# A change to a kernel

A Trainium2 kernel in raw Bass. Each change is traced through the code before it is run; then its result is given, and at the end why.

## The inputs

From the reference program:

~~~python
D_MODEL = 2048
BATCH = 1
SEQ = 256
DEPTH = 1
DEC_BATCH = 8
DEC_SEQ = 1
PAST_LEN = 2048
PAGE_SIZE = 128
HEAD_DIM = 128
N_HEADS = D_MODEL // HEAD_DIM
N_HEADS_SB = N_HEADS // 4
N_HEADS_MEM = 4
N_HEADS_DIL = N_HEADS - N_HEADS_SB - N_HEADS_MEM
W_DIL = N_HEADS_DIL * HEAD_DIM
W_SB = N_HEADS_SB * HEAD_DIM
W_MEM = N_HEADS_MEM * HEAD_DIM
PROJ_W = 3 * W_DIL + 3 * W_SB + W_MEM
DIL_PATTERNS = ((128, 1), (512, 4), (2048, 16))
WIN_MAX = max(w for w, _ in DIL_PATTERNS)
N_MEM = 256
D_FF = ((8 * D_MODEL // 3 + 255) // 256) * 256
ROPE_THETA = 10000.0
RMS_EPS = 1e-6
HALF_STEP = 0.5
Q_BLOCK = 128
ATTN_SCALE = HEAD_DIM ** -0.5
SB_BIAS_INIT = -6.0
POOL_NUM, POOL_DEN = 5, 4
kernel_name = 'hymba_dilated_stickbreak_memory_decoder_step'
~~~

The reference program's inputs, by name, type and shape:

~~~text
x_prompt: float32 [1, 256, 2048]
x_sample: float32 [8, 1, 2048]
mem_prompt: float32 [1, 256, 2048]
cache_win_k: float32 [1, 8, 2048, 8, 128]
cache_win_v: float32 [1, 8, 2048, 8, 128]
cache_sb_k: float32 [1, 160, 128, 4, 128]
cache_sb_v: float32 [1, 160, 128, 4, 128]
cache_mem_k: float32 [1, 8, 256, 4, 128]
cache_mem_v: float32 [1, 8, 256, 4, 128]
page_table: int32 [8, 16]
g_ffn1_pre: float32 [1, 2048]
w_ffn1_gu: float32 [1, 2048, 11264]
w_ffn1_down: float32 [1, 5632, 2048]
g_ffn1_post: float32 [1, 2048]
g_mix_pre: float32 [1, 2048]
w_in: float32 [1, 2048, 5120]
sb_bias: float32 [1, 4]
g_mem: float32 [1, 2048]
w_mem_kv: float32 [1, 2048, 1024]
g_out_a: float32 [1, 1024]
g_out_b: float32 [1, 512]
g_out_m: float32 [1, 512]
w_out: float32 [1, 2048, 2048]
g_mix_post: float32 [1, 2048]
g_ffn2_pre: float32 [1, 2048]
w_ffn2_gu: float32 [1, 2048, 11264]
w_ffn2_down: float32 [1, 5632, 2048]
g_ffn2_post: float32 [1, 2048]
~~~

## The kernel

This version passes the check below. Parts that the changes do not touch are left out, as marked.

~~~python
from contextlib import ExitStack
import numpy as np
import concourse.bass as bass
from concourse import mybir
F32 = mybir.dt.float32
F32R = mybir.dt.float32r
I32 = mybir.dt.int32
ACT = mybir.ActivationFunctionType
ALU = mybir.AluOpType
AX = mybir.AxisListType
P = 128
D_MODEL = 2048
SEQ = 256
DEC = 8
TOK = SEQ + DEC
# ... lines 16 to 18 left out
PAST = 2048
PAGE = 128
PAGES = PAST // PAGE
HD = 128
H_WIN, H_SB, H_MEM = 8, 4, 4
HEADS = H_WIN + H_SB + H_MEM
W_WIN, W_SB, W_MEM = H_WIN * HD, H_SB * HD, H_MEM * HD
N_MEM = 256
# ... lines 27 to 31 left out
AHEAD = 3
# ... lines 33 to 36 left out
CH_FFN2 = CH_OUT + 16
CH_END = CH_FFN2 + 12 * FF_STEPS
G_MEM, G_PRE1, G_POST1, G_PREM, G_OUT, G_POSTM, G_PRE2, G_POST2 = range(0, 128, 16)
IN_GROUPS = [0, 1, 6, 9, 2, 3, 7, 4, 5, 8]
KB, VA, VB = 8, 12, 20
WIN_PARTS = [(1920, 1, 128), (0, 16, 96), (1536, 4, 96)]
# ... lines 43 to 48 stand in the diff
    with ExitStack() as ctx:
        def sb(name, shape, dt=F32, where=ctx):
# ... lines 51 to 61 stand in the diff
        G = sb("G", [P, P])
        ident = sb("ident", [P, P])
        ones = sb("ones", [P, P])
        tri = sb("tri", [P, P])
        cosT = sb("cosT", [P, TOK])
        sinT = sb("sinT", [P, TOK])
        win_count = sb("win_count", [P, 2, SEQ])
        sb_mask = sb("sb_mask", [P, 2, SEQ])
# ... lines 70 to 72 left out
        bias = sb("bias", [P, H_SB])
        pages = sb("pages", [1, DEC * PAGES], I32)
        root = sb("root", [P, TOK])
        r_pre = sb("r_pre", [P, TOK])
        r_post = sb("r_post", [P, TOK])
        sq = sb("sq", [P, 2, TOK])
        acc = sb("acc", [P, 3, TOK])
        with ExitStack() as part:
            xh = sb("xh", [P, KT, TOK], F32R, part)
            xl = sb("xl", [P, KT, TOK], F32R, part)
# ... lines 83 to 89 stand in the diff
        xh_space = sb("xh_space", [P, 2 * KT * TOK])
        with ExitStack() as part:
            x_rows = sb("x_rows", [P, 2, D_MODEL], F32, part)
        with ExitStack() as part:
            qT = sb("qT", [P, HEADS, TOK], F32, part)
        y = sb("y", [P, KT, TOK])
        with ExitStack() as part:
# ... lines 97 to 100 left out
        with ExitStack() as part:
            mem_rows = sb("mem_rows", [P, 2, D_MODEL], F32, part)
            memvT = sb("memvT", [P, H_MEM, N_MEM], F32, part)
            mem_out = sb("mem_out", [P, 2, W_MEM], F32, part)
        with ExitStack() as part:
            sb("keys_half", [P, VA * TOK], F32, part)
            zt = sb("zt", [P, 512], F32, part)
# ... lines 108 to 113 stand in the diff
            gain_rows = sb("gain_rows", [P, P], F32, part)
        with ExitStack() as part:
            swap = sb("swap", [P, 8, TOK], F32, part)
        v_rows = sb("v_rows", [P, 2, 12 * HD])
        with ExitStack() as part:
            q_s = sb("q_s", [DEC, D_MODEL], F32, part)
        with ExitStack() as part:
            q_rows = sb("q_rows", [P, D_MODEL], F32, part)
        with ExitStack() as part:
            sm = sb("sm", [P, 2, 2, SEQ], F32, part)
            pT = sb("pT", [P, 2, 2, SEQ], F32, part)
        head_space = sb("head_space", [P, D_MODEL])
        zsb = sb("zsb", [P, PAGES, DEC, H_SB])
        zw = sb("zw", [P, DEC, 3, H_WIN])
        zm = sb("zm", [P, DEC, 2, H_MEM])
        zb = sb("zb", [P, 96])
        small = sb("small", [P, 6, 96])
# ... lines 131 to 136 stand in the diff
        first_loaded, const_loaded, rows_loaded, mem_loaded = sem("first_loaded"), sem("const_loaded"), sem("rows_loaded"), sem("mem_loaded")
        eps_ready = sem("eps_ready")
        gains_turned, gains_ready = sem("gains_turned"), sem("gains_ready")
        turned, turn_read = sem("turned"), sem("turn_read")
        NORMS = ["mem", "ffn1", "post1", "mix", "out_a", "out_b", "out_m", "postm", "ffn2", "post2"]
        PREPS = ["mem", "ffn1", "mix", "out", "ffn2"]
        squared = {s: sem(f"squared_{s}") for s in NORMS}
        summed = sem("summed")
        rooted = sem("rooted")
        r_ready = sem("r_ready")
        x_ready = {s: sem(f"x_ready_{s}") for s in ("mix", "out", "ffn2", "end")}
        xh_ready = {s: sem(f"xh_ready_{s}") for s in PREPS}
        xl_ready = {s: sem(f"xl_ready_{s}") for s in PREPS}
        g_done, u_done, d_done = ([sem(f"{n}_done{l}") for l in range(2)] for n in "gud")
        g_read, silu_done, gate_ready, u_read, hh_made, hl_made, y_added = (
            [sem(f"{n}{l}") for l in range(2)]
            for n in ("g_read", "silu_done", "gate_ready", "u_read", "hh_made", "hl_made", "y_added"))
        memp_done, memp_read = sem("memp_done"), sem("memp_read")
        mem_turned, mem_rows_made = sem("mem_turned"), sem("mem_rows_made")
        in_done, in_read = sem("in_done"), sem("in_read")
        out_done, out_read = sem("out_done"), sem("out_read")
        roped, dve_step, act_step, pool_step = sem("roped"), sem("dve_step"), sem("act_step"), sem("pool_step")
        q_turned, q_s_made, q_stored = sem("q_turned"), sem("q_s_made"), sem("q_stored")
        kv_turned, kv_rows_made, stored = sem("kv_turned"), sem("kv_rows_made"), sem("stored")
        q_loaded = [sem(f"q_loaded{i}") for i in range(2)]
        k_loaded = [sem(f"k_loaded{i}") for i in range(K_SLOTS)]
        v_loaded = [sem(f"v_loaded{i}") for i in range(V_SLOTS)]
        x_parked, x_back, kv_scaled, sample_sq = (sem(n) for n in ("x_parked", "x_back", "kv_scaled", "sample_sq"))
# ... lines 165 to 171 stand in the diff
        s_soft, s_spent, s_rem, s_arg, s_weight = (
            sem(n) for n in ("s_soft", "s_spent", "s_rem", "s_arg", "s_weight"))
        banks_open = sem("banks_open")
        mem_stored, y_stored = sem("mem_stored"), sem("y_stored")
        rows_stored = [sem(f"rows_stored{i}") for i in range(2)]
        sample_out = sem("sample_out")
        scored, s_free, a_made, e_made, p_made, b_done, c_made, pt_made, o_done, o_read = (
            sem(n) for n in ("scored", "s_free", "a_made", "e_made", "p_made", "b_done", "c_made", "pt_made",
                             "o_done", "o_read"))
        y_turned, y_rows_made = sem("y_turned"), [sem(f"y_rows_made{i}") for i in range(2)]
        def nth(name):
            return NORMS.index(name) + 1
# ... lines 184 to 187 left out
        def per_head(ap, n):
            return ap.rearrange("p (b h) -> p b h", h=n)
        def heads_first(ap):
            return ap.rearrange("p h b -> p b h")
        def over_heads(t, n):
            return t[:].rearrange("p (a t) -> p a t", a=1).to_broadcast([P, n, TOK])
        def take_rows(eng, r):
# ... lines 195 to 198 left out
            if r % 2 == 0:
                eng.activation(dst, src, ACT.Copy).then_inc(y_rows_made[0], 1)
# ... lines 201 to 204 left out
        def _(sp):
            def load_const(tile, src):
                sp.dma_start(tile, src).then_inc(const_loaded, 16)
# ... lines 208 to 211 left out
            for tile, src in ((gain_rows, gains), (ident, consts["ident"]), (ones, consts["ones"])):
# ... lines 213 to 252 left out
            def load_in(n):
                g, c = divmod(n, 4)
                if n < 40:
                    src, col = win_, IN_GROUPS[g]
                else:
                    src, col = wout, g - 10
                load_chunk(CH_IN + n, c, src[:, 4 * c:4 * c + 4, 512 * col:512 * col + 512])
            def load_tile(b, k, dst, done, pool, window, memory):
# ... lines 261 to 267 left out
                elif k < TILES_B - 1:
                    at, step, n = WIN_PARTS[k - PAGES // 2]
                    src = window[0][bass.ds(b, 1)][:, at:at + step * (n - 1) + 1:step]
                    sp.dma_start(dst[0:n], src.rearrange("a p h d -> p (a h d)")).then_inc(done, 32)
                else:
                    src = memory[0][bass.ds(b, 1)].rearrange("a (t p) h d -> p (a t) (h d)", p=P)
                    sp.dma_start(dst.rearrange("p (t n) -> p t n", t=2), src).then_inc(done, 32)
# ... lines 275 to 280 left out
            sp.wait_ge(squared["mix"], KT)
            sp.wait_ge(xl_ready["mix"], KT)
            sp.dma_start(x_park, xT[:].rearrange("p k t -> p (k t)")).then_inc(x_parked, 16)
            sp.wait_ge(const_loaded, 16 * 8)
            sp.wait_ge(q_stored, 16)
            sp.wait_ge(x_parked, 16)
            n = 16 + 6
            for b in range(DEC):
                for k in range(TILES_B):
                    if k == 0:
                        sp.wait_ge(k_used, b * TILES_B + PAGES // 2)
                        load_queries(b, H_WIN, H_SB, q_loaded[0])
                    if k == PAGES // 2:
                        sp.wait_ge(k_used, b * TILES_B + TILES_B)
                        load_queries(b, H_WIN + H_SB, H_MEM, q_loaded[1])
# ... lines 296 to 315 stand in the diff
            ffn(1, CH_FFN2)
            for r in range(12):
                t, q = r % 3, r // 3
                sp.wait_ge(y_rows_made[r % 2], r // 2 + 1)
                if t < 2:
                    dst, src = y_prompt[0, P * t:P * t + P, 512 * q:512 * q + 512], out_rows[:, t]
                else:
                    dst, src = y_sample[:, 0, 512 * q:512 * q + 512], out_rows_s
                sp.dma_start(dst, src[:, 512 * q:512 * q + 512]).then_inc(y_stored, 16)
            sp.wait_ge(y_stored, 16 * 12)
        @block.tensor
        def _(pe):
            def unit(v, slot, rh, rl, k0, bank, width, first, last, done=None, guard=None):
                pe.wait_ge(lo_made, v + 1)
                for j in range(4):
# ... lines 331 to 333 left out
                    for kk in range(2):
# ... lines 335 to 338 left out
                        mm = pe.matmul(out, w_lo, rh(k0 + kk), start=False, stop=last and kk == 1)
                    if last and j < 3:
                        mm.then_inc(done, 1)
                mm.then_inc(unit_used, 1)
            def group(v, width, bank, done, guard, ready=None):
# ... lines 344 to 348 left out
            def sum_partitions(name, bank, a=0, width=TOK):
                pe.wait_ge(squared[name], {"out_a": H_WIN, "out_b": H_SB, "out_m": H_MEM}.get(name, KT))
                pe.matmul(ps[bank][:, 0:width], ones[:], acc[:, a, 0:width], start=True, stop=True
                          ).then_inc(summed, 1)
# ... lines 353 to 355 left out
            for k in range(KT):
                if k >= 4:
                    pe.wait_ge(turn_read, k - 3)
                for t in range(2):
                    mm = pe.transpose(ps[k % 4][:, P * t:P * t + P], mem_rows[:, t, P * k:P * k + P], ident[:])
# ... lines 361 to 378 left out
            for i, src in enumerate((memkT, memvT)):
                for t in range(2):
                    for h in range(H_MEM):
                        mm = pe.transpose(ps[2 * i + t][:, P * h:P * h + P], src[:, h, P * t:P * t + P], ident[:])
# ... lines 383 to 441 left out
            for b in range(4):
                for h in range(4):
                    mm = pe.transpose(ps[4 + b][0:DEC, HD * h:HD * h + HD], qT[:, 4 * b + h, SEQ:TOK], ident[:])
# ... lines 445 to 452 left out
            for r in range(18):
# ... lines 454 to 456 left out
                for h in range(4):
                    src = kv[:, 4 * grp + h]
                    if t < 2:
                        mm = pe.transpose(out[:, HD * h:HD * h + HD], src[:, P * t:P * t + P], ident[:])
                    else:
                        mm = pe.transpose(out[0:DEC, HD * h:HD * h + HD], src[:, SEQ:TOK], ident[:])
# ... lines 463 to 467 left out
            for d in range(1, PAGES):
                w = (PAGES - d) * 32
                mm = pe.matmul(ps[5][:, 0:w], ones[:], spent[:, 512 - w:512], start=False, stop=d == PAGES - 1,
                               skip_group_check=True)
            mm.then_inc(s_rem, 1)
            pe.wait_ge(p_ready, 3)
            for c in range(3):
                pe.matmul(ps[4][:, 0:64], ones[:], zw[:, :, c, :], start=c == 0, stop=c == 2)
            for c in range(2):
                mm = pe.matmul(ps[4][:, 64:96], ones[:], zm[:, :, c, :], start=c == 0, stop=c == 1)
            mm.then_inc(den_done, 1)
            ORDER = list(range(HEADS))
            def score(i):
                h, bank = ORDER[i], i % 2
                if i >= 2:
                    pe.wait_ge(s_free if i - 2 < H_WIN + H_SB else e_made, i - 1)
                if H_WIN <= h < H_WIN + H_SB:
                    for t in range(2):
                        mm = pe.matmul(ps[bank][:, SEQ * t:SEQ * t + SEQ],
                                       kv[:, KB + h - H_WIN, P * t:P * t + P], qT[:, h, 0:SEQ],
                                       start=True, stop=True)
                else:
                    keys = kv[:, h, 0:SEQ] if h < H_WIN else memkT[:, h - H_WIN - H_SB]
                    for t in range(2):
                        mm = pe.matmul(ps[bank][:, SEQ * t:SEQ * t + SEQ], qT[:, h, P * t:P * t + P], keys,
                                       start=True, stop=True)
                mm.then_inc(scored, 1)
            def turn(i):
                h, bank = ORDER[i], 2 + i % 2
# ... lines 497 to 499 left out
                if H_WIN <= h < H_WIN + H_SB:
                    out = ps[bank]
                    pe.matmul(out[:, 0:SEQ], tri[:], spent[:, 0:SEQ], start=True, stop=False)
                    pe.matmul(out[:, 0:SEQ], ones[:], spent[:, SEQ:512], start=False, stop=True)
                    mm = pe.matmul(out[:, SEQ:512], tri[:], spent[:, SEQ:512], start=True, stop=True)
                else:
                    for kt in range(2):
                        for qt in range(2):
                            mm = pe.transpose(ps[bank][:, SEQ * kt + P * qt:SEQ * kt + P * qt + P],
# ... lines 509 to 515 stand in the diff
                for kt in range(2):
                    if h < H_WIN + H_SB:
                        val = v_rows[:, kt, HD * h:HD * h + HD]
# ... lines 519 to 556 stand in the diff
            u_out = unit_of(CH_OUT)
            for g in range(4):
                def guard(j):
                    if g == 0:
                        pe.wait_ge(o_read, HEADS)
                    elif g == 1:
                        wait_one(j, rooted, nth("out_m"))
                    else:
                        pe.wait_ge(out_read, 4 * (g - 2) + j + 1)
                group(u_out + 8 * g, TOK, 4 * ((g + 1) % 2), out_done, guard, xl_ready["out"] if g == 0 else None)
            pe.wait_ge(out_read, 16)
            sum_partitions("postm", 0)
            ffn(1, CH_FFN2, "ffn2", lambda j: wait_one(j, rooted, nth("postm")), lambda j: None, lambda: None)
            pe.wait_ge(rooted, nth("post2"))
            for r in range(12):
# ... lines 572 to 576 left out
                for k in range(4):
                    src = xT[:, 4 * q + k]
                    if t < 2:
                        mm = pe.transpose(ps[r % 8][:, P * k:P * k + P], src[:, P * t:P * t + P], ident[:])
                    else:
                        mm = pe.transpose(ps[r % 8][0:DEC, P * k:P * k + P], src[:, SEQ:TOK], ident[:])
                mm.then_inc(y_turned, 1)
        @block.scalar
        def _(act):
# ... lines 586 to 597 left out
            def upper(name, k, ready, n, gain):
                act.wait_ge(ready, n)
                src = qT if name == "out" else xT
                width = N_MEM if name == "mem" else TOK
# ... lines 602 to 632 left out
            def ffn(l, base, name, ready, ready_n, gain, before):
# ... lines 634 to 654 left out
                with act.Fori(0, (FF_STEPS - 1) // 2) as pair:
                    i = pair * 2 + 1
                    for a in range(2):
                        at = u0 - 8 + 24 * a + AHEAD
# ... lines 659 to 713 left out
            for r in range(18):
                grp, t = r // 3, r % 3
                act.wait_ge(kv_turned, r + 1)
                if grp < 3 or t == 2:
                    slot = used % 2
# ... lines 719 to 774 left out
            def turned_weights(i):
                par = i % 2
                if is_sb(i):
# ... lines 778 to 780 left out
                    act.activation(pT[:, par].rearrange("p t q -> p (t q)"), low[:], ACT.Exp
                                   ).then_inc(s_weight, 1)
                    return
                act.wait_ge(c_made, i + 1)
                if i >= 2:
                    act.wait_ge(o_done, i - 1)
                act.activation(pT[:, par].rearrange("p t q -> p (t q)"), ps[2 + par][:], ACT.Copy
# ... lines 788 to 794 stand in the diff
                    exps(i + 1)
                turned_weights(i)
                if i + 1 < HEADS and is_sb(i + 1):
# ... lines 798 to 803 stand in the diff
            u_out = unit_of(CH_OUT)
            for slot in range(2):
                act.wait_ge(rows_stored[slot], 16 * 6)
            for c in range(8):
                for k in (2 * c, 2 * c + 1):
                    upper("out", k, x_ready["out"], k + 1, None)
# ... lines 810 to 822 left out
        def _(dve):
            steps = 0
            def step(ins):
                nonlocal steps
                ins.then_inc(dve_step, 1)
                steps += 1
            def settle():
                dve.wait_ge(dve_step, steps)
            def split(c, i=0, per=24):
# ... lines 832 to 837 left out
                dve.tensor_tensor(wl[:, c % UNIT_SLOTS], raw[:, (c // 2) % RAW_SLOTS, part],
                                  wh[:, c % UNIT_SLOTS].bitcast(F32), ALU.subtract).then_inc(lo_made, 1)
            def lower(name, k, gain):
                dve.wait_ge(xh_ready[name], k + 1)
                src = qT if name == "out" else xT
                width = N_MEM if name == "mem" else TOK
# ... lines 844 to 895 left out
            def ffn(l, base, name, gain, post_gain, then, bring_in=None):
# ... lines 897 to 937 left out
                with dve.Fori(0, (FF_STEPS - 1) // 2) as pair:
                    i = pair * 2 + 1
                    for a in range(2):
                        at = u0 - 8 + 24 * a
# ... lines 942 to 996 left out
            def sequence(b):
                dve.wait_ge(q_loaded[0], b * 16 + 16)
                for k in range(TILES_B):
                    slot = k % K_SLOTS
                    if k == PAGES // 2:
                        dve.wait_ge(q_loaded[1], b * 32 + 32)
                    dve.wait_ge(k_loaded[slot], b * (32 * TILES_B // K_SLOTS) + 32 * (k // K_SLOTS + 1))
                    def dot(n, at, q_head, col):
                        keys = k_cache[0:n, slot, at:at + HD]
                        return dve.tensor_tensor_reduce(keys, keys, q_rows[0:n, HD * q_head:HD * q_head + HD],
                                                        1.0, 0.0, ALU.mult, ALU.add, zb[0:n, col:col + 1])
                    if k < PAGES // 2:
                        for j in range(2):
                            for h in range(H_SB):
                                ins = dot(P, 512 * j + HD * h, H_WIN + h, 4 * (2 * k + j) + h)
                    elif k < TILES_B - 1:
                        part = k - PAGES // 2
                        for h in range(H_WIN):
                            ins = dot(WIN_PARTS[part][2], HD * h, h, 64 + 8 * part + h)
                    else:
                        for t in range(2):
                            for h in range(H_MEM):
                                ins = dot(P, 512 * t + HD * h, H_WIN + H_SB + h, 88 + 4 * t + h)
                    ins.then_inc(k_used, 1)
                dve.wait_ge(k_used, b * TILES_B + 2 * TILES_B)
                dve.tensor_copy(zsb[:, :, bass.ds(b, 1), :], zb[:, 0:64].rearrange(
                    "p (g b h) -> p g b h", g=PAGES, b=1)).then_inc(z_kept, 1)
                dve.tensor_copy(zw[:, bass.ds(b, 1)].rearrange("p b c h -> p (b c h)"), zb[:, 64:88]
                                ).then_inc(z_kept, 1)
                dve.tensor_copy(zm[:, bass.ds(b, 1)].rearrange("p b c h -> p (b c h)"), zb[:, 88:96]
                                ).then_inc(z_kept, 1)
                dve.wait_ge(z_kept, b * 3 + 3)
# ... lines 1029 to 1038 left out
            dve.tensor_tensor(per_head(small[:, 0, 0:64], H_WIN), heads_first(qT[:, 0:H_WIN, SEQ:TOK]),
                              heads_first(kv[:, 0:H_WIN, SEQ:TOK]), ALU.mult).then_inc(new_prod, 1)
# ... lines 1041 to 1054 left out
            for c in range(3):
                dve.tensor_tensor(zw[:, :, c, :], zw[:, :, c, :], top_w, ALU.subtract).then_inc(p_arg, 1)
            for c in range(2):
                dve.tensor_tensor(zm[:, :, c, :], zm[:, :, c, :], top_m, ALU.subtract).then_inc(p_arg, 1)
# ... lines 1059 to 1061 left out
            for c in range(3):
                dve.tensor_scalar(zw[:, :, c, :], zw[:, :, c, :], part_count[:, c:c + 1], None, ALU.mult
                                  ).then_inc(p_ready, 1)
            dve.wait_ge(s_rem, 1)
            dve.tensor_tensor(low[:], low[:], ps[5][:], ALU.subtract).then_inc(s_arg, 1)
            dve.wait_ge(den_done, 1)
            step(dve.scalar_tensor_tensor(out=small[:, 4, 0:64], in0=small[:, 3, 0:64], scalar=3.0,
                                          in1=ps[4][:, 0:64], op0=ALU.mult, op1=ALU.add))
            step(dve.tensor_copy(small[:, 4, 64:96], ps[4][:, 64:96]))
            step(dve.scalar_tensor_tensor(out=small[:, 5, 0:64], in0=small[:, 3, 0:64], scalar=3.0,
                                          in1=small[:, 5, 0:64], op0=ALU.mult, op1=ALU.mult))
            settle()
            step(dve.reciprocal(small[:, 4], small[:, 4]))
            dve.wait_ge(unit_used, unit_of(CH_IN + 40))
# ... lines 1076 to 1081 stand in the diff
                par = i % 2
                if is_sb(i):
                    dve.wait_ge(e_made, i + 1)
                    step(dve.scalar_tensor_tensor(out=spent[:], in0=zt[:], scalar=0.0, in1=soft[:], op0=ALU.max,
                                                  op1=ALU.add))
                    step(dve.scalar_tensor_tensor(out=low[:], in0=zt[:], scalar=0.0, in1=soft[:], op0=ALU.min,
                                                  op1=ALU.subtract))
                    settle()
                    dve.tensor_tensor(spent[:], spent[:], sb_mask[:].rearrange("p t s -> p (t s)"), ALU.mult
# ... lines 1091 to 1108 left out
                dve.tensor_scalar(mx[:, par, 2:4], mx[:, par, 0:2], -SCALE, None, ALU.mult).then_inc(a_made, 1)
            def second_pass(i):
                par = i % 2
                if is_sb(i):
                    dve.wait_ge(c_made, i + 1)
                    dve.tensor_tensor(low[:], low[:], ps[2 + par][:], ALU.subtract).then_inc(s_arg, 1)
                    dve.wait_ge(s_weight, 2 + i - H_WIN)
# ... lines 1116 to 1120 left out
                if i < H_WIN:
                    for t in range(2):
                        step(dve.tensor_tensor_reduce(sm[:, par, t], sm[:, par, t], win_count[:, t], 1.0, 0.0,
                                                      ALU.mult, ALU.add, mx[:, par, 4 + t:5 + t]))
                    settle()
                step(dve.reciprocal(mx[:, par, 4:6], mx[:, par, 4:6]))
                settle()
                for t in range(2):
                    ins = dve.tensor_scalar(sm[:, par, t], sm[:, par, t], mx[:, par, 4 + t:5 + t], None, ALU.mult)
                ins.then_inc(b_done, 1)
            first_pass(0)
            for i in range(HEADS):
                if i + 1 < HEADS and not is_sb(i + 1):
                    first_pass(i + 1)
# ... lines 1135 to 1148 stand in the diff
                                   qT[:, :, SEQ:TOK], qT[:, :, SEQ:TOK], ALU.mult))
            settle()
            for a, (h, n) in enumerate(((0, H_WIN), (H_WIN, H_SB), (H_WIN + H_SB, H_MEM))):
                dve.tensor_reduce(acc[:, a, SEQ:TOK], zt[:, DEC * h:DEC * (h + n)].rearrange(
                    "p (h b) -> p b h", b=DEC), AX.X, ALU.add).then_inc(sample_sq, 1)
            r_heads = (r_pre, r_post, r_out)
            for name, r in zip(("out_a", "out_b", "out_m"), r_heads):
                invert(name, r)
            dve.wait_ge(r_ready, nth("out_a"))
            dve.wait_ge(r_ready, nth("out_b"))
            dve.wait_ge(r_ready, nth("out_m"))
            dve.wait_ge(sample_out, 3)
            dve.wait_ge(o_read, HEADS)
            def normed(c):
                if c < 8:
                    for h in (2 * c, 2 * c + 1):
                        r = r_heads[0 if h < H_WIN else 1 if h < H_WIN + H_SB else 2]
                        dve.scalar_tensor_tensor(out=qT[:, h], in0=qT[:, h],
                                                 scalar=G[:, G_OUT + h:G_OUT + h + 1], in1=r[:],
                                                 op0=ALU.mult, op1=ALU.mult).then_inc(x_ready["out"], 1)
# ... lines 1169 to 1191 left out
        def _(pool):
            steps = 0
            def settled(ins):
                nonlocal steps
                ins.then_inc(pool_step, 1)
                steps += 1
                pool.wait_ge(pool_step, steps)
            def squares(name, src, tiles, ready, a=0, width=TOK, before=None):
                if before is not None:
                    pool.wait_ge(summed, nth(before))
                for n, k in enumerate(tiles):
                    ready(k)
                    x = src[:, k, 0:width]
                    if n == 0:
                        pool.tensor_tensor(acc[:, a, 0:width], x, x, ALU.mult).then_inc(squared[name], 1)
                        continue
                    settled(pool.tensor_tensor(sq[:, k % 2, 0:width], x, x, ALU.mult))
                    pool.wait_ge(squared[name], n)
                    pool.tensor_tensor(acc[:, a, 0:width], acc[:, a, 0:width], sq[:, k % 2, 0:width], ALU.add
                                       ).then_inc(squared[name], 1)
                pool.wait_ge(squared[name], len(tiles))
            def add_square(name, k, before):
                if k == 0:
                    pool.wait_ge(summed, nth(before))
                pool.wait_ge(sq_made[name], k + 1)
                if k == 0:
                    pool.tensor_copy(acc[:, 0], sq[:, 0]).then_inc(squared[name], 1)
                else:
                    pool.wait_ge(squared[name], k)
                    pool.tensor_tensor(acc[:, 0], acc[:, 0], sq[:, k % 2], ALU.add).then_inc(squared[name], 1)
            def update(name, before=None):
                for k in range(KT):
                    pool.wait_ge(y_scaled[name], k + 1)
                    pool.tensor_tensor(xT[:, k], xT[:, k], y[:, k], ALU.add).then_inc(x_ready[name], 1)
                    if before is not None and k >= 1:
                        add_square(name, k - 1, before)
                if before is not None:
# ... lines 1229 to 1234 stand in the diff
            pool.memset(y[:], 0.0).then_inc(y_added[0], 16)
            squares("ffn1", xT, tiles, lambda k: pool.wait_ge(turn_read, KT + k + 1), before="mem")
            pool.wait_ge(mem_rows_made, 4)
            for t in range(2):
                store(nmk_p[0, 0, P * t:P * t + P].rearrange("s h d -> s (h d)"), mem_out[:, t], mem_stored)
                store(nmv_p[0, 0, P * t:P * t + P].rearrange("s h d -> s (h d)"), memv[:, t], mem_stored)
            def ffn(l):
                with pool.Fori(0, FF_STEPS) as s:
                    for j in range(4):
                        pool.wait_ge(silu_done[l], s * 4 + (j + 1))
                        pool.tensor_tensor(gate[:, j], gate[:, j], r_pre[:], ALU.mult).then_inc(gate_ready[l], 1)
# ... lines 1246 to 1251 left out
            def split(c, i=0):
                pool.wait_ge(hi_made, i * 16 + (c + 1))
                part = slice(2 * (c % 2), 2 * (c % 2) + 2)
                pool.tensor_tensor(wl[:, c % UNIT_SLOTS], raw[:, (c // 2) % RAW_SLOTS, part],
                                   wh[:, c % UNIT_SLOTS].bitcast(F32), ALU.subtract).then_inc(lo_made, 1)
            def scale_kv(g, block):
                for j in range(4):
                    pool.wait_ge(in_read, g * 4 + (j + 1))
                    x = kv[:, bass.ds(block + j, 1)].rearrange("p a t -> p (a t)")
                    pool.tensor_tensor(x, x, r_pre[:], ALU.mult).then_inc(kv_scaled, 1)
# ... lines 1262 to 1278 left out
            for r in range(18):
                grp, t = r // 3, r % 3
                dst_p, dst_s, col = ((nwk_p, nwk_s, 0), (nwk_p, nwk_s, 4), (nsk_p, nsk_s, 0),
                                     (nwv_p, nwv_s, 0), (nwv_p, nwv_s, 4), (nsv_p, nsv_s, 0))[grp]
                if t < 2:
                    dst = dst_p[0, 0, P * t:P * t + P, col:col + 4].rearrange("s h d -> s (h d)")
                else:
                    dst = dst_s[0, :, 0, col:col + 4].rearrange("s h d -> s (h d)")
                pool.wait_ge(kv_rows_made, r + 1)
                if grp < 3 or t == 2:
                    store(dst, rows[0:(P if t < 2 else DEC), used % 2], rows_stored[used % 2])
                    used += 1
                else:
# ... lines 1292 to 1301 stand in the diff
            update("ffn2", "postm")
            pool.memset(y[:], 0.0).then_inc(y_added[1], 16)
            ffn(1)
            for k in range(KT):
                add_square("post2", k, "ffn2")
            update("end")
# ... lines 1308 to 1310 left out
def shape_constants():
    f = np.float32
    p = np.arange(P)
    inv_freq = np.power(f(10000.0), -np.arange(HD // 2, dtype=f) / f(HD // 2))
    pos = np.concatenate([np.arange(SEQ), np.full(DEC, PAST)]).astype(f)
# ... lines 1316 to 1321 left out
    before = (s.T < q.T).astype(f)
    parts = np.zeros((P, 3), f)
    for c, (at, step, n) in enumerate(WIN_PARTS):
# ... lines 1325 to 1336 left out
def kernel(x_prompt, x_sample, mem_prompt, cache_win_k, cache_win_v, cache_sb_k, cache_sb_v,
# ... lines 1338 to 1346 left out
    def given(name, a):
        a = _np.ascontiguousarray(a)
        arrays[name] = a
        return nc.dram_tensor(name, a.shape, _mybir.dt.from_np(a.dtype), kind="ExternalInput").ap()
# ... lines 1351 to 1370 left out
~~~

## The check

Each version is built for the chip and then run in the instruction-level simulator with its race detector on. The run must end, and the outputs must be finite and agree with the reference within bounds. A version can fail by a data race, a semaphore race, a deadlock, NaN or inf, wrong values, a read of memory that it has not written, or a refusal by the build. The simulator fills memory that was never written with NaN and refuses most reads of bytes that still belong to an earlier tile.

## Change 1, to the kernel above

~~~diff
--- before.py
+++ after.py
@@ -43,6 +43,23 @@
 TILES_B = PAGES // 2 + 3 + 1
 K_SLOTS = 4
 V_SLOTS = 6
+SPLIT_SLOTS = 3
+V_TILES = DEC * TILES_B
+SHARE = 7
+def sum_of(tile, j):
+    b, k = divmod(tile, TILES_B)
+    if k < PAGES // 2:
+        return 4 * b, k == 0 and j == 0, k == PAGES // 2 - 1 and j == 1
+    if k < TILES_B - 1:
+        return 4 * b + 1 + j, k == PAGES // 2, k == TILES_B - 2
+    return 4 * b + 3, j == 0, j == 1
+def tile_rows(tile):
+    k = tile % TILES_B
+    return WIN_PARTS[k - PAGES // 2][2] if PAGES // 2 <= k < TILES_B - 1 else P
+def sums_ended(tile):
+    return [sum_of(tile, j)[0] for j in range(2) if tile >= 0 and sum_of(tile, j)[2]]
+def share(i):
+    return range(min(SHARE * i, V_TILES), min(SHARE * (i + 1), V_TILES))
 def decoder_step(nc, x_prompt, x_sample, mem_prompt, win_k, win_v, sb_k, sb_v, mem_k, mem_v, page_table,
                  gains, w_gu, w_down, w_in, sb_bias, w_mem_kv, w_out, consts, outs):
     (y_prompt, y_sample, nwk_p, nwv_p, nsk_p, nsv_p, nmk_p, nmv_p, nwk_s, nwv_s, nsk_s, nsv_s) = outs
@@ -51,11 +68,19 @@
             return where.enter_context(nc.sbuf_tensor(name, shape, dt))
         def sem(name):
             return ctx.enter_context(nc.semaphore(name))
+        with ExitStack() as part:
+            sb("first_chunks", [P, 2, 4, 512], F32, part)
+            vh = [sb(f"vh{i}", [P, 1024], F32R, part) for i in range(2)]
+            vl = [sb(f"vl{i}", [P, 1024], F32R, part) for i in range(2)]
         raw = sb("raw", [P, RAW_SLOTS, 4, 512])
         wh = sb("wh", [P, UNIT_SLOTS, 2, 512], F32R)
         wl = sb("wl", [P, UNIT_SLOTS, 2, 512], F32R)
         with ExitStack() as part:
             k_cache = sb("k_cache", [P, K_SLOTS, 1024], F32, part)
+        with ExitStack() as part:
+            weights = sb("weights", [P, 2 * TILES_B, DEC, 8], F32R, part)
+            sums = sb("sums", [8, 3, 512], F32, part)
+            vl.append(sb("vl2", [P, 1024], F32R, part))
         xT = sb("xT", [P, KT, TOK])
         memkT = sb("memkT", [P, H_MEM, N_MEM])
         memv = sb("memv", [P, 2, W_MEM])
@@ -83,7 +108,9 @@
         with ExitStack() as part:
             v_cache = sb("v_cache", [P, V_SLOTS, 1024], F32, part)
             rows = sb("rows", [P, 2, 512], F32, part)
-            mask_far = sb("mask_far", [P, 2, SEQ], F32, part)
+            vh.append(sb("vh2", [P, 1024], F32R, part))
+        with ExitStack() as part:
+            o_rows = sb("o_rows", [DEC, 2, D_MODEL], F32, part)
         with ExitStack() as part:
             out_rows = sb("out_rows", [P, 2, D_MODEL], F32, part)
             out_rows_s = sb("out_rows_s", [DEC, D_MODEL], F32, part)
@@ -108,6 +135,7 @@
             soft = sb("soft", [P, 512], F32, part)
             low = sb("low", [P, 512], F32, part)
             spent = sb("spent", [P, 512], F32, part)
+            mask_far = sb("mask_far", [P, 2, SEQ], F32, part)
         kv = sb("kv", [P, 24, TOK])
         with ExitStack() as part:
             xs_rows = sb("xs_rows", [DEC, D_MODEL], F32, part)
@@ -131,6 +159,7 @@
         mx = sb("mx", [P, 2, 6])
         ps = [ctx.enter_context(nc.psum_tensor(f"ps{i}", [P, 512], F32)) for i in range(8)]
         q_scratch = nc.dram_tensor("q_scratch", (DEC, D_MODEL), F32, kind="Internal").ap()
+        o_scratch = nc.dram_tensor("o_scratch", (DEC, 4, 2, 4 * 512), F32, kind="Internal").ap()
         x_park = nc.dram_tensor("x_park", (P, KT * TOK), F32, kind="Internal").ap()
         w_loaded = [sem(f"w_loaded{i}") for i in range(RAW_SLOTS)]
         hi_made, lo_made, unit_used = sem("hi_made"), sem("lo_made"), sem("unit_used")
@@ -165,7 +194,11 @@
         UPDATES = ["mix", "ffn2", "end"]
         y_scaled = {s: sem(f"y_scaled_{s}") for s in UPDATES}
         sq_made = {s: sem(f"sq_made_{s}") for s in ("post1", "mix", "postm", "ffn2", "post2")}
-        k_used, v_used, z_kept = sem("k_used"), sem("v_used"), sem("z_kept")
+        k_used, z_kept = sem("k_used"), sem("z_kept")
+        weight_hi, weight_lo = sem("weight_hi"), sem("weight_lo")
+        vh_made, vl_made, v_weighed = sem("vh_made"), sem("vl_made"), sem("v_weighed")
+        sum_taken, sum_stored = sem("sum_taken"), [sem(f"sum_stored{i}") for i in range(3)]
+        o_loaded, o_joined, o_turned = sem("o_loaded"), sem("o_joined"), sem("o_turned")
         new_prod, new_score = sem("new_prod"), sem("new_score")
         top_part, top_all, p_arg, p_exp, p_ready, den_done = (
             sem(n) for n in ("top_part", "top_all", "p_arg", "p_exp", "p_ready", "den_done"))
@@ -296,20 +329,30 @@
                         load_queries(b, 0, H_WIN, q_loaded[1])
                     sp.wait_ge(k_used, (b + 1) * TILES_B + k - K_SLOTS + 1)
                     load_tile(b, k, k_cache[:, k % K_SLOTS], k_loaded[k % K_SLOTS], sb_k, win_k, mem_k)
-                    if k % 4 == 3 and n < 44:
+                    if k % 4 == 3 and n < 42:
                         load_in(n)
                         n += 1
             sp.wait_ge(unit_used, unit_of(CH_IN + 40))
             def load_values(b, first):
                 for k in range(0, TILES_B, 3):
                     if not (first and k < V_SLOTS):
-                        sp.wait_ge(v_used, b * TILES_B + (k + 2 - V_SLOTS + 1))
+                        sp.wait_ge(vl_made, b * TILES_B + (k + 2 - V_SLOTS + 1))
                     for kk in (k + 1, k, k + 2):
                         load_tile(b, kk, v_cache[:, kk % V_SLOTS], v_loaded[kk % V_SLOTS], sb_v, win_v, mem_v)
             load_values(0, True)
             with sp.Fori(1, DEC) as b:
                 load_values(b, False)
-            sp.wait_ge(k_used, (DEC + 1) * TILES_B)
+            for i in range(3):
+                sp.wait_ge(sum_stored[i], 16 * len(range(i, 4 * DEC, 3)))
+            sp.wait_ge(vl_made, V_TILES)
+            for h in range(4):
+                for part in range(2):
+                    at = 512 * h + HD * h
+                    sp.dma_start(o_rows[:, part].rearrange("b (g h c) -> b g h c", g=4, h=4)[:, :, h],
+                                 o_scratch[:, :, part, at:at + HD]).then_inc(o_loaded, 16)
+            sp.wait_ge(v_weighed, V_TILES)
+            for n in range(42, 44):
+                load_in(n)
             sp.dma_start(xT[:].rearrange("p k t -> p (k t)"), x_park).then_inc(x_back, 16)
             for n in range(44, 56):
                 load_in(n)
@@ -509,7 +552,7 @@
                                               sm[:, i % 2, qt, P * kt:P * kt + P], ident[:])
                 mm.then_inc(c_made, 1)
             def weigh(i):
-                h, bank = ORDER[i], 4 + i % 2
+                h, half = ORDER[i], slice(SEQ * (i % 2), SEQ * (i % 2) + SEQ)
                 if i >= 2:
                     pe.wait_ge(o_read, i - 1)
                 pe.wait_ge(pt_made, i + 1)
@@ -519,38 +562,41 @@
                     else:
                         at = HD * (h - H_WIN - H_SB)
                         val = memv[:, kt, at:at + HD]
-                    mm = pe.matmul(ps[bank][:, 0:SEQ], val, pT[:, i % 2, kt], start=kt == 0, stop=kt == 1)
+                    mm = pe.matmul(ps[4][:, half], val, pT[:, i % 2, kt], start=kt == 0, stop=kt == 1)
                 mm.then_inc(o_done, 1)
             pe.wait_ge(kv_rows_made, 18)
             score(0)
             score(1)
             pe.wait_ge(banks_open, 1)
-            def sequence(b):
-                for k in range(TILES_B):
-                    slot = k % V_SLOTS
-                    pe.wait_ge(v_loaded[slot], 32 * ((b * TILES_B + k) // V_SLOTS + 1))
-                    if k < PAGES // 2:
-                        cols = [(P, 512 * j + HD * h, 64 + 4 * b + h, zsb[:, 2 * k + j, b, h:h + 1])
-                                for j in range(2) for h in range(H_SB)]
-                    elif k < TILES_B - 1:
-                        part = k - PAGES // 2
-                        n = WIN_PARTS[part][2]
-                        cols = [(n, HD * h, 8 * b + h, zw[0:n, b, part, h:h + 1]) for h in range(H_WIN)]
-                    else:
-                        cols = [(P, 512 * t + HD * h, 96 + 4 * b + h, zm[:, b, t, h:h + 1])
-                                for t in range(2) for h in range(H_MEM)]
-                    for i, (n, at, col, weight) in enumerate(cols):
-                        mm = pe.matmul(ps[7][:, col:col + 1], v_cache[0:n, slot, at:at + HD], weight,
-                                       start=b == 0 and k == 0 and i == 0, stop=True, skip_group_check=True)
-                    mm.then_inc(v_used, 1)
-            pe.wait_ge(s_weight, 1)
+            def weigh_values(tile):
+                b, k = divmod(tile, TILES_B)
+                n, slot = tile_rows(tile), tile % SPLIT_SLOTS
+                pe.wait_ge(vl_made, tile + 1)
+                for j in range(2):
+                    number, first, last = sum_of(tile, j)
+                    if first and number >= 3:
+                        pe.wait_ge(sum_taken, number - 2)
+                    out = ps[5 + number % 3]
+                    part = slice(512 * j, 512 * j + 512)
+                    pe.matmul(out[0:8, :], weights[0:n, 2 * k + j, b], vh[slot][0:n, part],
+                              start=first, stop=False, skip_group_check=True)
+                    mm = pe.matmul(out[0:4, :], weights[0:n, 2 * k + j, b, 0:4], vl[slot][0:n, part],
+                                   start=False, stop=last, skip_group_check=True)
+                mm.then_inc(v_weighed, 1)
+            pe.wait_ge(weight_lo, 5)
             for i in range(HEADS):
                 turn(i)
                 if i + 2 < HEADS:
                     score(i + 2)
-                if i % 2 == 0:
-                    sequence(i // 2)
+                for tile in share(i):
+                    weigh_values(tile)
                 weigh(i)
+            pe.wait_ge(sum_taken, 4 * DEC)
+            pe.wait_ge(o_joined, 1)
+            for h in range(HEADS):
+                mm = pe.transpose(ps[5][:, DEC * h:DEC * h + DEC], o_rows[:, 0, HD * h:HD * h + HD],
+                                  ident[0:DEC, 0:DEC])
+            mm.then_inc(o_turned, 1)
             pe.wait_ge(sample_sq, 3)
             for i, name in enumerate(("out_a", "out_b", "out_m")):
                 sum_partitions(name, i, a=i)
@@ -788,7 +834,29 @@
                                ).then_inc(pt_made, 1)
             def take_output(i):
                 act.wait_ge(o_done, i + 1)
-                act.activation(qT[:, i, 0:SEQ], ps[4 + i % 2][:, 0:SEQ], ACT.Copy).then_inc(o_read, 1)
+                act.activation(qT[:, i, 0:SEQ], ps[4][:, SEQ * (i % 2):SEQ * (i % 2) + SEQ], ACT.Copy
+                               ).then_inc(o_read, 1)
+            def upper_values(tile):
+                act.wait_ge(v_loaded[tile % V_SLOTS], 32 * (tile // V_SLOTS + 1))
+                if tile >= SPLIT_SLOTS:
+                    act.wait_ge(v_weighed, tile - SPLIT_SLOTS + 1)
+                n, slot = tile_rows(tile), tile % SPLIT_SLOTS
+                act.activation(vh[slot][0:n], v_cache[0:n, tile % V_SLOTS], ACT.Copy).then_inc(vh_made, 1)
+            def take_sums(tile):
+                for number in sums_ended(tile):
+                    act.wait_ge(v_weighed, tile + 1)
+                    if number >= 3:
+                        act.wait_ge(sum_stored[number % 3], 16 * (number // 3))
+                    act.activation(sums[:, number % 3], ps[5 + number % 3][0:8, :], ACT.Copy
+                                   ).then_inc(sum_taken, 1)
+            act.wait_ge(s_weight, 1)
+            act.activation(weights[:, 0:PAGES, :, 0:4], zsb[:], ACT.Copy).then_inc(weight_hi, 1)
+            act.wait_ge(p_ready, 3)
+            for c in range(3):
+                act.activation(weights[:, PAGES + 2 * c:PAGES + 2 * c + 2, :, 0:4],
+                               zw[:, :, c].rearrange("p b (a h) -> p a b h", a=2), ACT.Copy).then_inc(weight_hi, 1)
+            act.activation(weights[:, PAGES + 6:PAGES + 8, :, 0:4], zm[:].rearrange("p b t h -> p t b h"), ACT.Copy
+                           ).then_inc(weight_hi, 1)
             exps(0)
             for i in range(HEADS):
                 if i + 1 < HEADS and not is_sb(i + 1):
@@ -798,6 +866,12 @@
                     exps(i + 1)
                 if i >= 1:
                     take_output(i - 1)
+                for tile in share(i):
+                    upper_values(tile)
+                    take_sums(tile - 2)
+                    if tile == V_TILES - 1:
+                        take_sums(tile - 1)
+                        take_sums(tile)
             take_output(HEADS - 1)
             for i, (name, n) in enumerate((("out_a", W_WIN), ("out_b", W_SB), ("out_m", W_MEM))):
                 take_root(name, i, n, ("mix", "out_a", "out_b")[i])
@@ -1076,6 +1150,13 @@
             step(dve.tensor_scalar(mask_far[:].rearrange("p t s -> p (t s)"),
                                    win_count[:].rearrange("p t s -> p (t s)"), 0.5, FAR, ALU.is_lt, ALU.mult))
             settle()
+            for i, (at, n, z) in enumerate(
+                    [(0, PAGES, zsb[:])]
+                    + [(PAGES + 2 * c, 2, zw[:, :, c].rearrange("p b (a h) -> p a b h", a=2)) for c in range(3)]
+                    + [(PAGES + 6, 2, zm[:].rearrange("p b t h -> p t b h"))]):
+                dve.wait_ge(weight_hi, i + 1)
+                dve.tensor_tensor(weights[:, at:at + n, :, 4:8], z, weights[:, at:at + n, :, 0:4].bitcast(F32),
+                                  ALU.subtract).then_inc(weight_lo, 1)
             dve.memset(mx[:], 0.0).then_inc(banks_open, 1)
             dve.wait_ge(banks_open, 1)
             def first_pass(i):
@@ -1135,14 +1216,25 @@
                 second_pass(i)
                 if i + 1 < HEADS and is_sb(i + 1):
                     first_pass(i + 1)
-            dve.wait_ge(v_used, DEC * TILES_B)
-            step(dve.tensor_tensor(small[:, 5, 0:64], small[:, 5, 0:64], ps[7][:, 0:64], ALU.add))
+                for tile in share(i):
+                    dve.wait_ge(vh_made, tile + 1)
+                    n, slot = tile_rows(tile), tile % SPLIT_SLOTS
+                    dve.tensor_tensor(vl[slot][0:n], v_cache[0:n, tile % V_SLOTS], vh[slot][0:n].bitcast(F32),
+                                      ALU.subtract).then_inc(vl_made, 1)
+                if i == HEADS - 2:
+                    dve.wait_ge(o_loaded, 16 * 8)
+                    dve.tensor_tensor(o_rows[:, 0], o_rows[:, 0], o_rows[:, 1], ALU.add).then_inc(o_joined, 1)
+            dve.wait_ge(o_turned, 1)
+            o_all = ps[5][:, 0:HEADS * DEC].rearrange("p (h b) -> p h b", b=DEC)
+            step(dve.tensor_tensor(per_head(small[:, 5, 0:64], H_WIN), per_head(small[:, 5, 0:64], H_WIN),
+                                   heads_first(o_all[:, 0:H_WIN]), ALU.add))
             settle()
             dve.tensor_tensor(heads_first(qT[:, 0:H_WIN, SEQ:TOK]), per_head(small[:, 5, 0:64], H_WIN),
                               per_head(small[:, 4, 0:64], H_WIN), ALU.mult).then_inc(sample_out, 1)
-            dve.tensor_copy(heads_first(qT[:, H_WIN:H_WIN + H_SB, SEQ:TOK]), per_head(ps[7][:, 64:96], H_SB)
+            dve.tensor_copy(qT[:, H_WIN:H_WIN + H_SB, SEQ:TOK], o_all[:, H_WIN:H_WIN + H_SB]
                             ).then_inc(sample_out, 1)
-            dve.tensor_tensor(heads_first(qT[:, H_WIN + H_SB:HEADS, SEQ:TOK]), per_head(ps[7][:, 96:128], H_MEM),
+            dve.tensor_tensor(heads_first(qT[:, H_WIN + H_SB:HEADS, SEQ:TOK]),
+                              heads_first(o_all[:, H_WIN + H_SB:HEADS]),
                               per_head(small[:, 4, 64:96], H_MEM), ALU.mult).then_inc(sample_out, 1)
             dve.wait_ge(sample_out, 3)
             step(dve.tensor_tensor(zt[:, 0:HEADS * DEC].rearrange("p (h b) -> p h b", b=DEC),
@@ -1229,6 +1321,25 @@
                     add_square(name, KT - 1, before)
             def store(dst, src, s=stored):
                 pool.dma_start(dst, src).then_inc(s, 16)
+            def store_sum(number):
+                pool.wait_ge(sum_taken, number + 1)
+                b, group = number // 4, (2, 0, 1, 3)[number % 4]
+                pool.dma_start(o_scratch[b, group].rearrange("a (h n) -> (a h) n", h=4), sums[:, number % 3]
+                               ).then_inc(sum_stored[number % 3], 16)
+            def head_square(name, a, h, n):
+                pool.wait_ge(o_read, h + 1)
+                x = qT[:, h, 0:SEQ]
+                if n == 0:
+                    if a == 0:
+                        pool.wait_ge(summed, nth("mix"))
+                    pool.tensor_tensor(acc[:, a, 0:SEQ], x, x, ALU.mult).then_inc(squared[name], 1)
+                    return
+                settled(pool.tensor_tensor(sq[:, h % 2, 0:SEQ], x, x, ALU.mult))
+                pool.wait_ge(squared[name], n)
+                pool.tensor_tensor(acc[:, a, 0:SEQ], acc[:, a, 0:SEQ], sq[:, h % 2, 0:SEQ], ALU.add
+                                   ).then_inc(squared[name], 1)
+                if h in (H_WIN - 1, H_WIN + H_SB - 1):
+                    pool.wait_ge(squared[name], n + 1)
             tiles = list(range(KT))
             squares("mem", xT, tiles, lambda k: pool.wait_ge(turn_read, k + 1), width=N_MEM)
             pool.wait_ge(turned, 2 * KT)
@@ -1292,10 +1403,19 @@
                     store(dst, v_rows[:, t, 512 * (grp - 3):512 * (grp - 3) + 512])
             pool.wait_ge(top_part, 2)
             pool.partition_all_reduce(small[:, 2], small[:, 1], P, bass.bass_isa.ReduceOp.max).then_inc(top_all, 1)
-            for a, (name, hs) in enumerate((("out_a", range(0, 8)), ("out_b", range(8, 12)),
-                                            ("out_m", range(12, 16)))):
-                squares(name, qT, list(hs), lambda k: pool.wait_ge(o_read, k + 1), a=a, width=SEQ,
-                        before="mix" if a == 0 else None)
+            for i in range(HEADS):
+                for tile in share(i):
+                    for number in sums_ended(tile - 2):
+                        store_sum(number)
+                    if tile == V_TILES - 1:
+                        for number in sums_ended(tile - 1) + sums_ended(tile):
+                            store_sum(number)
+                if i < H_WIN:
+                    head_square("out_a", 0, i, i)
+                elif i < H_WIN + H_SB:
+                    head_square("out_b", 1, i, i - H_WIN)
+                else:
+                    head_square("out_m", 2, i, i - H_WIN - H_SB)
             for k in range(KT):
                 add_square("postm", k, "out_m")
             pool.wait_ge(x_back, 16)
~~~

### Trace

1. Hunks in order.
- Constants `SPLIT_SLOTS = 3`, `V_TILES = 96`, `SHARE = 7`; helpers `sum_of`, `tile_rows`, `sums_ended`, `share`.
- `vh0/1`, `vl0/1` alias `raw` after `first_chunks`; `weights`, `sums`, `vl2` alias `xT`; `vh2` takes the place of `mask_far`; `o_rows` aliases `v_cache`; `mask_far` moves after `spent`.
- DRAM `o_scratch`; new semaphores replace `v_used`.
- SP: early `load_in` stops at 42; value loads wait on `vl_made`; gather into `o_rows`; the wait on `k_used` goes; `load_in(42..43)` and the `xT` restore come later.
- PE: `weigh` writes halves of `ps[4]`; `weigh_values` uses `ps[5..7]`; 16 transposes into `ps[5]`.
- ACT: `take_output` reads halves of `ps[4]`; `upper_values`, `take_sums`, the `weights` high part.
- DVE: the `weights` low part, `vl`, the join, reads of `ps[5]`.
- Pool: `store_sum`, `head_square` interleaved.

2. Sums. For b = 0: tiles 0..7 give number 0; tiles 8..10 give numbers 1 and 2, ending at tile 10; tile 11 gives number 3. Number 31 ends at tile 95, so 32 sums match `sum_taken, 4 * DEC`. `sum_stored` targets are 16 × 11, 11, 10. `share(13)` is 91..95; `share(14)` and `share(15)` are empty. The weights index `2 * k + j` gives 0..15, 16..21, 22..23, as ACT writes them. Each bank `ps[5 + number % 3]` is reused only after `pe.wait_ge(sum_taken, number - 2)`, the read of number − 3, so no two open groups share a bank.

3. Can that reuse deadlock? Tile 11 (number 3) needs `sum_taken` ≥ 1: sum 0 ends at tile 7 and is taken after `upper_values(9)`. Tile 12 (number 4) needs sum 1, which ends at tile 10 and is taken after `upper_values(12)`; that waits `v_weighed` ≥ 10, then 11, both reachable by PE. Tile 20 needs sum 2, taken at the same point. Tile 21 also starts nothing new. Number 6 at tile 20 (j = 1) needs `sum_taken` ≥ 4, sum 3, taken after `upper_values(13)`. Sum 4 ends at tile 19 and is taken after tile 21 in `share(3)`; it needs `sum_stored[1]` ≥ 16, stored by Pool in `share(1)` after `head_square` 0, which needs `o_read` ≥ 1. ACT gives that in iteration 1 before its tiles. The chain moves.

4. Join. DVE at i = 14 waits `o_loaded` 128, which needs all sums stored. Pool stores sum 31 in iteration 13, after `head_square` 12, needing `take_output(12)` in ACT iteration 13. DVE has finished `second_pass(14)` by then, which PE `turn(14)` reaches after `weigh(13)`. No cycle forms in the printed waits. `o_rows` overwrites `v_cache` only after `vl_made` = 96, which follows every ACT and DVE read. In `o_scratch` row (a h) holds 512 columns, so head h's diagonal block starts at 512h + 128h, as `at` says. Group order (2, 0, 1, 3) places window heads 0..7, then stick-breaking, then memory.

5. Split slots. `vh[slot]` rewrite waits `v_weighed` ≥ tile − 2, which follows PE's read and DVE's read of tile − 3. The `vl` rewrite inherits it through `vh_made`. SP refilling slot of tiles k..k+2 waits `vl_made` ≥ k − 3, i.e. tiles up to k − 4 = (k+2) − 6 consumed. This closes.

6. Aliases. `first_chunks` is 2 × 4 × 512 × 4 = 16384 bytes, two chunks of `raw`; the four split tiles cover bytes 16384..32768, raw slots 2 and 3. That agrees with holding back `load_in(42)` and `(43)` until `v_weighed` = 96, provided the slot numbering of `CH_IN` fits; that constant and `RAW_SLOTS` are left out. `weights` is 24 × 8 × 8 × 4 = 6144 bytes, `sums` 6144, `vl2` 4096: 16384, within `xT` at 16 × 264 × 4 = 16896. The restore of `xT` waits on `v_weighed` and all `sum_stored`. The writes follow `s_weight` ≥ 1, which descends from key loads issued after `x_parked`. The removed `k_used` wait is implied by the same chain.

7. `weigh` against `take_output`. Both halves lie in one bank: `ps[4]` is 512 fp32, one 2 KiB bank, and both use all 128 partitions. PE's guard is unchanged: `if i >= 2: pe.wait_ge(o_read, i - 1)`, meaning `take_output(i - 2)` is done. Before the change `weigh(i)` wrote bank 4 + i % 2 while ACT read the other bank. Now `weigh(i)` writes the bank that `take_output(i - 1)` reads. Is there another ordering? ACT in iteration i runs `turned_weights(i)`, which raises `pt_made` to i + 1, and only afterwards `take_output(i - 1)`. So `pt_made` does not order them.

8. Does the tile stream order them? For i = 1, PE runs `weigh_values(7..13)` before `weigh(1)`; these wait `vl_made` ≥ 8, which needs `vh_made` ≥ 8 from `upper_values(7)`, issued on ACT after `take_output(0)`. The Trainium skill's page "PSUM — Partial Sum Buffer" states that the ScalarE queue is strict FIFO; `o_read` signals completion of the earlier read directly, and the later increment of `vh_made` covers it indirectly. For i = 1..13 this gives at best an indirect chain.

9. For i = 14 and 15 the share is empty. `weigh(14)` waits `o_read` ≥ 13 (`take_output(12)`) and `pt_made` ≥ 15. ACT raises `pt_made` to 15 in `turned_weights(14)` and next issues `take_output(13)`, reading `ps[4][:, 256:512]`. At that moment PE starts its matmuls into `ps[4][:, 0:256]`. `turn(14)` has lines left out, but it precedes `turned_weights(14)` and so cannot wait for `o_read` ≥ 14 without deadlocking. Nothing orders the pair, and both are released by the same event. The same holds for `weigh(15)` against `take_output(14)`. The same page states that two engines on one bank and quadrant collide even on disjoint columns. This is an unordered bank conflict.

10. Remaining places. `ps[5]` transposes wait `sum_taken` = 32 and `o_joined`. First use of `ps[5]` follows `banks_open`, after DVE's read of `ps[5]`. Window matmuls read `weights[0:n]` only, and the copies read `zw` on all partitions, as existing instructions do after `p_ready`; its initial fill is left out. `head_square` reuses `sq[:, h % 2]` after `squared` ≥ n − 1 has been waited in the previous head, and the extra wait covers group ends. The new matmuls take float32r on both operands with 8 and 4 output partitions; the Trainium skill does not say that this is refused.

11. Weighing. No printed line forces a refusal or a deadlock. The PE write and ACT read of bank 4 at heads 14 and 15 lack any ordering on every schedule. The forecast is a data race in the form of a PSUM bank conflict between `weigh(14)` and `take_output(13)`; a pass requires the detector to compare only bytes.

Verdict before the run: it fails with a data race (chance of passing: 42 in 100).

### Result

The version failed with a data race.

~~~text
PsumBankConflict: PSUM bank conflict (core 0): PE WRITE(ps4) and the earlier Activation READ(ps4) both use PSUM bank 4, partitions 0-31, and nothing orders them: the earlier instruction is Activation instruction #798 and engine PE is only synchronized with Activation instructions through #797.
Prior Instruction I-13221 : ACT Activation wait:S[o_done]>=14 out=[dt.float32@qT_set+3432:[[4224, 128], [1, 256]]] in=[dt.float32@ps4_set+256:[[512, 128], [1, 256]], 0, 1, 0] func=ActivationFunctionType.Copy  update:S[o_read]++1
Current Instruction I-8641 :  PE Matmult wait:S[pt_made]>=15 out=[dt.float32@ps4_set:[[512, 128], [1, 256]]] in=[dt.float32@pT_set:[[1024, 128], [1, 256]], dt.float32@memv_set+256:[[1024, 128], [1, 128]]] start_tensor_calc=True stop_tensor_calc=False tile_size=(128, 128) tile_position=(0, 0) 
~~~

## Trying a fix

Step 9 found this: Activation instruction #798 is `take_output(13)`, reading `ps4` from column 256 under `o_done>=14`, and the PE write at `pt_made>=15` is `weigh(14)`. The repair tried makes every `weigh(i)` wait for `take_output(i - 1)`, as `o_read` >= i.

~~~diff
--- before.py
+++ after.py
@@ -554,6 +554,6 @@
             def weigh(i):
                 h, half = ORDER[i], slice(SEQ * (i % 2), SEQ * (i % 2) + SEQ)
-                if i >= 2:
-                    pe.wait_ge(o_read, i - 1)
+                if i >= 1:
+                    pe.wait_ge(o_read, i)
                 pe.wait_ge(pt_made, i + 1)
                 for kt in range(2):
~~~

With `o_read` >= i, all earlier reads of `ps[4]` are complete before `weigh(i)`, heads 14 and 15 included. ACT reaches `take_output(i - 1)` without needing `weigh(i)`: it needs `o_done` >= i, given by `weigh(i - 1)`, and the passes before it need only earlier turns and scores. So no cycle appears. What remains is a fault hidden so far, in the left-out chunk slots, the gather through `o_scratch` or the float32r sums; the printed counts and space totals agree. Chance of passing: 85 in 100.

The patched version passed the check.

The pass confirms that `o_read` >= i orders the pair without a deadlock, and no second fault showed; the patched version was not run on a chip. It is a real cure, covering `weigh(15)` too. The two banks used before the change let `weigh(i)` overlap `take_output(i - 1)`; two halves of one bank cannot allow that. The tile stream and gather are kept, and the passing run called for no other mending. The try's argument against a cycle left something out: before `take_output(i - 1)` ACT also runs the tiles of `share(i - 1)`, which wait for `v_loaded`, `v_weighed` and `sum_stored`. In the printed lines none of these needs `weigh(i)`, so the conclusion stands.

## Why change 1 failed

The rule comes from the Trainium skill's "PSUM — Partial Sum Buffer": two engines that access one bank × quadrant at the same time collide, even on disjoint columns. On a chip, an overlap raises `PSUM_COLLISION` and can corrupt the read. Before the change `bank = 4 + i % 2` gave neighbouring heads different banks, so the wait for the output two heads back sufficed.

The trace in hindsight. Steps 7 and 9 decided it: one bank for both halves, and no tile chain once `share(14)` is empty. Step 7 is false in one part: for the stick-breaking heads 8..11, `turned_weights(i)` raises `s_weight` and returns, so it does not raise `pt_made` there. The statement holds for heads 14 and 15, where the verdict needs it.

The result settles step 11's doubt: the detector checks bank and quadrant, not bytes alone. It reported nothing at heads 1..13, which fits the indirect chain of step 8. The pair `weigh(15)` and `take_output(14)` was not reported, since the run had stopped at head 14; the patched version orders it. Step 6 (raw slot numbering, the removed `k_used` wait) and step 10 (fill of `zw`, float32r matmuls) rested on left-out lines or open rules; the patch leaves those lines untouched and the patched version passes in the simulator, which settles nothing about the chip.

To carry over. When two alternating PSUM banks are folded into column halves of one bank, check that the matmul into one half is ordered after completion of the other engine's read of the other half on the same quadrants, by a direct wait or by a chain of waits. Check it on every trip, above all the last trips where an interleaved stream of work has run out.
